# A change to a kernel

A Trainium2 kernel in raw Bass. Each change is traced through the code before it is run; then its result is given, and at the end why.

## The inputs

From the reference program:

~~~python
D_MODEL = 1024
BATCH = 1
SEQ = 256
DEPTH = 2
DEC_BATCH = 1
DEC_SEQ = 1024
PAST_LEN = 256
GRID_W = 64
EPS = 1e-6
ADA_CHUNKS = 6
DN_HEADS = 4
DN_DK = 128
DN_DV = 128
DN_CONV = 3
DN_CHUNK = 64
QK_WIDTH = DN_HEADS * DN_DK
V_WIDTH = DN_HEADS * DN_DV
POOL_WINDOWS = (2, 4, 8, 16)
POOL_GROUPS = 4
POOL_WIDTH = D_MODEL // 2
POOL_GW = POOL_WIDTH // POOL_GROUPS
OFF_Z = 2 * QK_WIDTH + V_WIDTH
OFF_AB = OFF_Z + V_WIDTH
OFF_POOL = OFF_AB + 4 * DN_HEADS
MIX0_IN = OFF_POOL + POOL_WIDTH
HY_WIDTH = D_MODEL
HY_ORDER = 2
HY_SHORT = 3
HY_EMB = 33
HY_BANDS = (HY_EMB - 1) // 2
HY_FFN = 64
HY_MAX_DECAY = math.log(1e-2) / 0.3
HY_MIN_DECAY = math.log(1e-2) / 1.5
FFN_HIDDEN = 2816
FFN_CONV = 3
kernel_name = 'hybrid_deltanet_pool_hyena_diffusion_step'
~~~

The reference program's inputs, by name, type and shape:

~~~text
x_prompt: float32 [1, 256, 1024]
x_sample: float32 [1, 1024, 1024]
state_l0_fwd: float32 [1, 4, 128, 128]
state_l0_bwd: float32 [1, 4, 128, 128]
c: float32 [1, 1024]
c_ctx: float32 [1024]
l0_ada_w: float32 [1024, 6144]
l0_ada_b: float32 [6144]
l0_norm1: float32 [1024]
l0_w_in: float32 [1024, 2576]
l0_dn_conv_w: float32 [3, 1536]
l0_dn_a_log: float32 [2, 4]
l0_dn_dt_bias: float32 [2, 4]
l0_dn_norm_w: float32 [128]
l0_pool_w: float32 [4, 128, 128]
l0_pool_scale: float32 [512]
l0_w_out: float32 [1024, 1024]
l0_norm2: float32 [1024]
l0_ffn_up: float32 [1024, 5632]
l0_ffn_conv_w: float32 [3, 3, 2816]
l0_ffn_conv_b: float32 [2816]
l0_ffn_down: float32 [2816, 1024]
l1_ada_w: float32 [1024, 6144]
l1_ada_b: float32 [6144]
l1_norm1: float32 [1024]
l1_w_in: float32 [1024, 3072]
l1_hy_short_w: float32 [3, 3072]
l1_hy_short_b: float32 [3072]
l1_hy_w1: float32 [33, 64]
l1_hy_b1: float32 [64]
l1_hy_w2: float32 [64, 64]
l1_hy_b2: float32 [64]
l1_hy_w3: float32 [64, 64]
l1_hy_b3: float32 [64]
l1_hy_w4: float32 [64, 4096]
l1_hy_freq: float32 [64]
l1_hy_bias: float32 [2, 1024]
l1_w_out: float32 [1024, 1024]
l1_norm2: float32 [1024]
l1_ffn_up: float32 [1024, 5632]
l1_ffn_conv_w: float32 [3, 3, 2816]
l1_ffn_conv_b: float32 [2816]
l1_ffn_down: float32 [2816, 1024]
final_norm: float32 [1024]
~~~

## The kernel

This version passes the check below. Parts that the changes do not touch are left out, as marked.

~~~python
import math
from contextlib import ExitStack
import concourse.bass as bass
import numpy as np
from concourse import mybir
F32 = mybir.dt.float32
F32R = mybir.dt.float32r
ALU = mybir.AluOpType
ACT = mybir.ActivationFunctionType
P = 128
D = 1024
KD = D // P
NS, NP_ = 1024, 256
N = NS + NP_
# ... lines 15 to 18 left out
HEADS = 4
# ... lines 20 to 46 left out
def constants():
    i = np.arange(P)
    r, c = i[:, None], i[None, :]
    sq = np.zeros((P, 8, P))
# ... lines 51 to 63 left out
    inv = np.zeros((4, N))
    for g, w in enumerate(WINDOWS):
        for a, n, _ in GROUPS:
# ... lines 67 to 81 left out
    lo, hi = math.log(1e-2) / 1.5, math.log(1e-2) / 0.3
# ... lines 83 to 116 left out
class Steps:
    def __init__(self, sem, names, rounds=1, before=0):
        self.sem, self.names, self.rounds, self.before = sem, list(names), rounds, before
# ... lines 120 to 122 left out
    def at(self, step, round_=0):
        return self.before + round_ * len(self.names) + self.index[step] + 1
    def end(self):
        return self.before + self.rounds * len(self.names)
    def did(self, step, round_=0):
        self.made += 1
        assert self.before + self.made == self.at(step, round_), (self.names, step, round_, self.made)
        return self.sem, 1
def build(nc, A, OUT):
    with ExitStack() as ctx:
        def sem(name):
            return ctx.enter_context(nc.semaphore(name))
        pieces = []
        PS = ctx.enter_context(nc.psum_tensor("PS", [P, 8, 512], F32))
        PSF = PS[:, :, :].rearrange("p b n -> p (b n)")
        class Region:
            def __init__(self, a, b):
                self.a, self.b = a, b
            def take(self, *shape, dtype=F32):
                n = math.prod(shape)
                self.a = -(-self.a // 8) * 8
                assert self.a + n <= self.b, (self.a, n, self.b)
                pieces.append(nc.alloc_sbuf_tensor_at(f"piece{len(pieces)}", [P, n], dtype, offset=BASE + 4 * self.a))
                v = pieces[-1][:, :]
                self.a += n
                if len(shape) == 2:
                    v = v.rearrange("p (a b) -> p a b", b=shape[1])
                if len(shape) == 3:
                    v = v.rearrange("p (a b c) -> p a b c", b=shape[1], c=shape[2])
                return v
            def half(self, *shape):
                v = self.take(*shape, dtype=F32R)
                return v, v.bitcast(F32)
        XT_AT, HT_AT, FIX_AT, W_AT = 0, KD * N, 3 * KD * N, 3 * KD * N + 1400
        XT = Region(XT_AT, HT_AT).take(KD, N)
        hr = Region(HT_AT, FIX_AT)
        (HH, HH32), (HL, HL32) = hr.half(KD, N), hr.half(KD, N)
# ... lines 160 to 162 left out
        ones = fix.take(P)
        MOD = fix.take(2, 48, 2)
        SCALE_A = fix.take(5, KD, 2)
        eps = fix.take(1)
# ... lines 167 to 169 left out
        def vec(name, i=0, n=1):
            return VC[:, VCOL[name] + i:VCOL[name] + i + n]
        def psum(bank, n):
            return PSF[:, bank * 512:bank * 512 + n]
# ... lines 174 to 179 left out
        def steps(name, names, rounds=1):
            handle, before = used.get(name) or (sem(name), 0)
            s = Steps(handle, names, rounds, before)
            used[name] = handle, s.end()
            everything.append(s)
            return s
# ... lines 186 to 190 left out
            def at(self, k):
                return self.sem, self.before + 16 * k
        def ended(eng, *which):
            for s in which:
                eng.wait_ge(s.sem, s.end())
# ... lines 196 to 239 left out
        def _(ve):
            ve.memset(VR, 0.0).then_inc(*ve0.did("zero_rows"))
            ve.memset(eps, EPS).then_inc(*ve0.did("eps"))
# ... lines 243 to 245 left out
            ve.wait_ge(ac0.sem, ac0.at("hi"))
            ve.tensor_tensor(CH[:, :, 2:4], CS, CH32[:, :, 0:2], ALU.subtract).then_inc(*ve00.did("lo"))
        @program("ac")
        def _(ac):
# ... lines 250 to 256 left out
            ac.activation(CH[:, :, 0:2], CS, ACT.Copy).then_inc(*ac0.did("hi"))
        def load_x(r, slots, pairs):
# ... lines 259 to 267 left out
                    eng.wait_ge(pe.sem, pe.at("hi", t - slots))
# ... lines 269 to 279 left out
            def low_channels(eng, t):
                eng.wait_ge(pe.sem, pe.at("lo", t))
                eng.tensor_copy(XT[:, 0:4, t * P:(t + 1) * P], PS[:, bank(t), :].rearrange("p (k t) -> p k t", t=P)).then_inc(*ve.did("lo", t))
            def high_channels(eng, t):
                eng.wait_ge(pe.sem, pe.at("hi", t))
                eng.activation(XT[:, 4:8, t * P:(t + 1) * P], PS[:, bank(t) + 1, :].rearrange("p (k t) -> p k t", t=P), ACT.Copy).then_inc(*ac.did("hi", t))
# ... lines 286 to 315 left out
        def _(ac):
            for n in range(NA):
# ... lines 318 to 320 left out
                ac.activation(AHI[n % 2][0], AW[n % RAWS], ACT.Copy).then_inc(*acA.did("hi", n))
# ... lines 322 to 324 left out
        def _(pe):
            pe.wait_ge(ve00.sem, ve00.at("lo"))
            for n in range(NA + 1):
                if n < NT:
                    x_turn(pe, n)
                if n < NA:
# ... lines 331 to 333 left out
                    for k in range(KD):
                        for w_n, w in enumerate((AHI, ALO)):
                            m = pe.matmul(PS[0:4, 2 + n % 2, :], CH[:, k, :], w[n % 2][0][:, k, :], start=k == 0 and w_n == 0, stop=k == KD - 1 and w_n == 1)
                    m.then_inc(*peA.did("rows", n))
                if n:
                    pe.wait_ge(veR.sem, veR.at("rows", n - 1))
                    for j in range(4):
                        c = (4 * (n - 1) + j) * 4
                        m = pe.transpose(PS[:, 4, c:c + 4], AR[(n - 1) % 2][0:4, j * P:(j + 1) * P], ident[0:4, 0:4])
                    m.then_inc(*peT0.did("turn", n - 1))
        @program("ve")
        def _(ve):
            for n in range(NA + 1):
                if n < NA:
                    ve.wait_ge(acA.sem, acA.at("hi", n))
# ... lines 349 to 351 left out
                if n:
# ... lines 353 to 355 left out
                    ve.tensor_copy(AR[(n - 1) % 2][0:4, :], PS[0:4, 2 + (n - 1) % 2, :]).then_inc(*veR.did("rows", n - 1))
                if 1 <= n <= NT:
                    x_low(ve, n - 1)
            ve.wait_ge(peT0.sem, peT0.end())
            ve.wait_ge(ac0.sem, ac0.at("cols1"))
            for layer in range(2):
                two = PS[:, 4, 192 * layer:192 * layer + 192].rearrange("p (m h j) -> p m h j", h=2, j=2)
                ve.tensor_tensor(MOD[:, layer], two[:, :, 0, :], bcast(vec(f"l{layer}_ada_b", 0, 48), 2), ALU.add).then_inc(*veM.did(f"hi{layer}"))
            ve.wait_ge(veM.sem, veM.at("hi1"))
            for layer in range(2):
                two = PS[:, 4, 192 * layer:192 * layer + 192].rearrange("p (m h j) -> p m h j", h=2, j=2)
# ... lines 367 to 374 left out
            for i in range(4):
                layer, second = divmod(i, 2)
                ve.tensor_tensor(SCALE_A[:, i], SCALE_A[:, i], bcast(vec(f"l{layer}_norm{second + 1}", 0, 8), 2),
                                 ALU.mult).then_inc(*veM.did(f"scale{i}"))
            ve.tensor_copy(SCALE_A[:, 4], bcast(vec("final_norm", 0, 8), 2)).then_inc(*veM.did("scale4"))
        prev = [pe0, ve0, ve00, ac0, peA, peT0, acA, veL, veR, veM] + x_steps
        LO_ON_VE = (2, 5, 7)
        def norm(prev, which, shift, early):
            r = Region(W_AT, W_AT + 7 * N)
            SQ = [r.take(N) for _ in range(2)]
            T = [r.take(N) for _ in range(4)]
            RS = r.take(N)
            ac = steps("ac_norm", ["sq"], KD)
            ac2 = steps("ac_norm_r", ["root"])
            ac3 = steps("ac_norm_m", sum([[f"s{k}", f"p{k}"] + ([] if k in LO_ON_VE else [f"hi{k}"]) for k in range(KD)], []))
            pe = steps("pe_norm", ["sum"], KD)
            ve = steps("ve_norm_r", ["inv"])
# ... lines 392 to 401 left out
            def _(eng):
                ended(eng, *prev)
                for k in range(KD):
                    eng.wait_ge(ac.sem, ac.at("sq", k))
                    for b, (a, n) in enumerate(CHUNKS):
                        m = eng.matmul(PS[:, b, 0:n], ones, SQ[k % 2][:, a:a + n], start=k == 0, stop=k == KD - 1)
                    m.then_inc(*pe.did("sum", k))
            @program("ac")
            def _(eng):
                ended(eng, *prev)
                for k in range(KD):
                    if k >= 2:
                        eng.wait_ge(pe.sem, pe.at("sum", k - 2))
                    eng.activation(SQ[k % 2], XT[:, k, :], ACT.Square).then_inc(*ac.did("sq", k))
                eng.wait_ge(pe.sem, pe.end())
                eng.activation(RS, psum(0, N), ACT.Sqrt, scale=1.0 / D, bias=eps).then_inc(*ac2.did("root"))
                early["ac"](eng)
                for k in range(KD):
                    eng.wait_ge(ve2.sem, ve2.at(f"p{k}"))
                    for (a, n, j), g in zip(GROUPS, "sp"):
                        dst = (HH[:, k] if k in LO_ON_VE else T[k % 4])[:, a:a + n]
                        eng.activation(dst, T[k % 4][:, a:a + n], ACT.Identity, bias=shift(k, j)).then_inc(*ac3.did(f"{g}{k}"))
                    if k not in LO_ON_VE:
                        eng.wait_ge(ac3.sem, ac3.at(f"p{k}"))
                        eng.activation(HH[:, k, :], T[k % 4], ACT.Copy).then_inc(*ac3.did(f"hi{k}"))
            @program("ve")
            def _(eng):
                eng.wait_ge(ac2.sem, ac2.at("root"))
                eng.reciprocal(RS, RS).then_inc(*ve.did("inv"))
                eng.wait_ge(ve.sem, ve.at("inv"))
# ... lines 432 to 450 left out
        def weight_ring(region, count):
# ... lines 452 to 454 left out
            class Ring:
# ... lines 456 to 462 left out
                        eng.wait_ge(self.ac.sem, self.ac.at("hi", i - 2))
# ... lines 464 to 466 left out
                def hi(self, eng, i, n=1024):
# ... lines 468 to 472 left out
                    eng.activation(HI[i % 2][0][:, 0:n], RAW[i % 2][:, 0:n], ACT.Copy).then_inc(*self.ac.did("hi", i))
# ... lines 474 to 476 left out
                    eng.wait_ge(self.ac.sem, self.ac.at("hi", i))
# ... lines 478 to 484 left out
        def product(eng, bank, weights, halves_of, first, last):
            wh, wl = weights
            xh, xl = halves_of
            for n_, (w, x) in enumerate(((wh, xh), (wh, xl), (wl, xh))):
                for b, (a, n) in enumerate(CHUNKS):
                    m = eng.matmul(PS[:, bank + b, 0:n], w, x[:, a:a + n], start=first and n_ == 0, stop=last and n_ == 2)
# ... lines 491 to 493 left out
        def mixer_even(before_norm, prev, h_ready, early):
            x_r = Region(XT_AT, HT_AT)
            PO, KT = x_r.take(HEADS, N), x_r.take(HEADS, N)
            r = Region(W_AT, ARENA)
            QT, VT = r.take(HEADS, N), r.take(HEADS, N)
            late = Region(r.a, r.a + 8712)
            ring_at = Region(r.a, r.a + 6144)
            r.a += 6144
            PADN = N + 4
            PAD, CV = r.take(PADN), r.take(PADN)
            POW, ABW = r.take(4, P), r.take(KD, 16)
            ABS, GG, BT, TA = r.take(NT, 16), r.take(NT, 8), r.take(NT, 8), r.take(NT, 8)
            DTB, ALOG = r.take(8), r.take(8)
            ABH, ABL = r.half(KD, 16), r.half(KD, 16)
            SQM, LVM = late.take(6, P), late.take(2, LEVELS, P)
            OT = Region(XT_AT, HT_AT).take(HEADS, N)
            top = Region(W_AT, W_AT + 2 * HEADS * N)
# ... lines 511 to 519 stand in the diff
            tiles = [("pool", g, POOL_AT + g * P) for g in range(4)]
            for kind, at in (("k", 512), ("q", 0), ("v", 1024), ("z", 1536)):
                tiles += [(kind, g, at + g * P) for g in range(HEADS)]
            n_t = len(tiles)
# ... lines 524 to 529 stand in the diff
            acB, poB = steps("ac_abw", ["hi"]), steps("po_abw", ["lo"])
            peAB = steps("pe_ab", ["ab"])
            ac = steps("ac_in0", ["s", "p"], n_t)
            acS = steps("ac_silu0", ["s", "p"], 12)
            veZ = steps("ve_zero0", ["pad", "upad"])
            ve_names, doubled = [], {}
            for g, w in enumerate(WINDOWS):
                doubled[g] = int(math.log2(w))
                ve_names += [f"pool{g}.d{i}" for i in range(doubled[g])] + [f"pool{g}.m{j}" for j in "sp"] + [f"pool{g}.u{j}" for j in "sp"]
# ... lines 539 to 541 left out
            def _(eng):
                ended(eng, *before_norm)
                for i, (kind, g, at) in enumerate(tiles):
                    ring.load(eng, i, w_in[:, :, at:at + P], (KD, P))
                    if i == 1:
                        ended(eng, *prev)
                        eng.dma_start(POW, A["l0_pool_w"].rearrange("g i o -> i g o")).then_inc(s_small, 16)
# ... lines 549 to 553 left out
                            eng.wait_ge(ve.sem, ve.at(f"pool{i - 2}.mp"))
                        eng.dma_start(INV, A["k_inv"][i - 1, :].partition_broadcast(P)).then_inc(s_inv, 16)
                for g in range(HEADS):
                    eng.wait_ge(ac.sem, ac.at("p", n_t - HEADS + g))
                    eng.dma_start(z_dram[g], (PAD, CV)[g % 2][:, 0:N]).then_inc(s_z[g % 2], 16)
            @program("pe")
            def _(eng):
                for i in range(n_t):
# ... lines 562 to 574 stand in the diff
                            m = eng.matmul(PS[:, 6, c * 16:(c + 1) * 16], x[:, k, c * P:(c + 1) * P], w[0][:, k, :],
                                           start=k == 0 and n_ == 0, stop=k == KD - 1 and n_ == 2)
                m.then_inc(*peAB.did("ab"))
# ... lines 578 to 583 stand in the diff
            def _(eng):
# ... lines 585 to 590 stand in the diff
                    if kind == "z":
                        if g < 2:
                            eng.wait_ge(acS.sem, acS.end())
                        else:
                            eng.wait_ge(s_z[g % 2], 16)
                    if kind == "pool" and g:
                        eng.wait_ge(ve.sem, ve.at(f"pool{g - 1}.up"))
                    if 5 <= i < 16:
                        eng.wait_ge(ve.sem, ve.at(f"conv{i - 5}.2"))
                    for a, n, j in GROUPS:
                        src = PSF[:, 1536 * (i % 2) + a:1536 * (i % 2) + a + n]
                        if kind == "pool":
                            at = GAP + a + GAP * j
                            m = eng.activation(UPAD[:, at:at + n], src, ACT.Copy)
                        elif kind == "z":
                            m = eng.activation((PAD, CV)[g % 2][:, a:a + n], src, ACT.Silu)
                        else:
                            at = 1 + a + 2 * j
                            m = eng.activation(PAD[:, at:at + n], src, ACT.Copy)
                        m.then_inc(*ac.did("sp"[j], i))
# ... lines 611 to 616 stand in the diff
            @program("po")
            def _(eng):
                ended(eng, *prev)
                for i in range(n_t):
                    if i >= 2:
                        ring.lo(eng, i)
                    if i == 4:
                        eng.wait_ge(acB.sem, acB.end())
                        eng.tensor_tensor(ABL[0], ABW, ABH[1], ALU.subtract).then_inc(*poB.did("lo"))
            @program("ve")
            def _(eng):
                ended(eng, *prev)
                eng.memset(PAD, 0.0).then_inc(*veZ.did("pad"))
                eng.memset(UPAD, 0.0).then_inc(*veZ.did("upad"))
                for g, w in enumerate(WINDOWS):
# ... lines 632 to 644 left out
                    for a, n, j in GROUPS:
                        at = GAP + a + GAP * j
                        eng.tensor_tensor(PO[:, g, a:a + n], src[:, at - w // 2:at - w // 2 + n], INV[:, a:a + n], ALU.mult)\
                            .then_inc(*ve.did(f"pool{g}.m{'sp'[j]}"))
                    eng.wait_ge(ve.sem, ve.at(f"pool{g}.mp"))
                    for a, n, j in GROUPS:
                        at = GAP + a + GAP * j
                        eng.tensor_tensor(PO[:, g, a:a + n], PO[:, g, a:a + n], UPAD[:, at:at + n], ALU.subtract)\
                            .then_inc(*ve.did(f"pool{g}.u{'sp'[j]}"))
                for i in range(12):
                    kind, g, _ = tiles[4 + i]
                    eng.wait_ge(ac.sem, ac.at("p", 4 + i))
                    if i:
                        eng.wait_ge(acS.sem, acS.at("p", i - 1))
                    for k in range(3):
                        wcol = vec("l0_dn_conv_w", 12 * k + pos[kind] + g)
                        src, dst = PAD[:, k:k + PADN - 2], CV[:, 1:PADN - 1]
                        if k:
                            eng.wait_ge(ve.sem, ve.at(f"conv{i}.{k - 1}"))
                            m = eng.scalar_tensor_tensor(dst, src, wcol, dst, ALU.mult, ALU.add)
# ... lines 665 to 723 stand in the diff
                eng.tensor_copy(ABS.rearrange("p t c -> p (t c)"), PS[:, 6, 0:160]).then_inc(*veG.did("copy"))
                eng.wait_ge(veG.sem, veG.at("copy"))
# ... lines 726 to 737 stand in the diff
                eng.scalar_tensor_tensor(GG, GG, -1.0, over(ALOG, NT), ALU.mult, ALU.mult).then_inc(*veG.did("ga"))
                eng.tensor_scalar(BT, BT, 1.0, None, ALU.add).then_inc(*veG.did("one"))
                eng.wait_ge(veG.sem, veG.at("one"))
                eng.reciprocal(BT, BT).then_inc(*veG.did("beta"))
            @program("po")
            def _(eng):
# ... lines 744 to 750 stand in the diff
            B = [{nm: buf(nm) for nm in ("L", "M0", "M1", "X", "Y", "R", "QK", "QD", "KD", "VB", "VN", "S")} for _ in range(2)]
            C = [{nm: late.take(4) for nm in ("gc", "gl", "eg", "egl", "cd", "nb")} for _ in range(2)]
            IT = NT
            LV = range(1, LEVELS)
            pn = ["gb", "gc", "kk", "qk", "kt", "vt", "xt"]
            for v in LV:
                pn += [f"r{v}"] + ([f"q{v}"] if v < LEVELS - 1 else []) + [f"u{v}"]
            pn += ["ks", "vn", "o", "ds"]
# ... lines 759 to 767 left out
            def chunk(it, d):
                first, count = (0, NS // P) if it < NS // P else (NS // P, NP_ // P)
# ... lines 770 to 773 left out
            def bank(d, b):
                return PS[:, 4 * d + b, :].rearrange("p (h t) -> p h t", t=P)
# ... lines 776 to 778 left out
            def _(eng):
                ended(eng, *part2)
# ... lines 781 to 786 left out
                for d, name in enumerate(("new_f", "new_b")):
                    eng.wait_ge(ve_d[d].sem, ve_d[d].end())
# ... lines 789 to 791 left out
            def _(eng):
                ended(eng, *part2)
                eng.wait_ge(s_mask, 32)
                def heads(d, b, f):
                    for hd in range(HEADS):
                        m = f(bank(d, b)[:, hd, :], hd)
                    return m
                for it in range(IT):
                    for d in DIRS:
# ... lines 801 to 804 left out
                        eng.matmul(PS[:, 4 * d, :], ones, bf["R"].rearrange("p h t -> p (h t)"), start=True, stop=True).then_inc(*pe.did("gb", it))
                        eng.matmul(PS[:, 4 * d + 3, 0:4], SQM[:, d, :], GG[:, chunk(it, d), 4 * d:4 * d + 4], start=True, stop=True).then_inc(*pe.did("gc", it))
                        cs = cols(it, d)
                        heads(d, 1, lambda o, hd: eng.matmul(o, KT[:, hd, cs], KT[:, hd, cs], start=True, stop=True)).then_inc(*pe.did("kk", it))
                        heads(d, 2, lambda o, hd: eng.matmul(o, KT[:, hd, cs], QT[:, hd, cs], start=True, stop=True)).then_inc(*pe.did("qk", it))
                    for d in DIRS:
# ... lines 811 to 813 left out
                        heads(d, 3, lambda o, hd: eng.transpose(o, KT[:, hd, cs], ident)).then_inc(*pe.did("kt", it))
                        eng.wait_ge(ve.sem, ve.at("gl", it))
                        eng.wait_ge(ac.sem, ac.at("eq", it))
                        heads(d, 0, lambda o, hd: eng.transpose(o, VT[:, hd, cs], ident)).then_inc(*pe.did("vt", it))
# ... lines 818 to 837 left out
                    for d in DIRS:
# ... lines 839 to 844 left out
                        heads(d, 3, lambda o, hd: eng.matmul(o, KT[:, hd, cs], bf["S"][:, hd, :], start=True, stop=True)).then_inc(*pe.did("ks", it))
# ... lines 846 to 859 left out
            def _(eng):
                ended(eng, *part2)
# ... lines 862 to 864 left out
                for it in range(IT):
                    for d in DIRS:
                        ve, bf, cc, c = ve_d[d], B[d], C[d], chunk(it, d)
                        tt(d, it, "gu", bf["R"], over(SQM[:, d, :], HEADS), bcast(GG[:, c, 4 * d:4 * d + 4], P), ALU.mult)
                    for d in DIRS:
                        pe, ve, bf, cc, c = pe_d[d], ve_d[d], B[d], C[d], chunk(it, d)
                        eng.wait_ge(pe.sem, pe.at("gc", it))
                        eng.tensor_copy(cc["gc"], PS[:, 4 * d + 3, 0:4]).then_inc(*ve.did("gc", it))
# ... lines 873 to 875 left out
                        tt(d, it, "tb", bf["QK"], bf["L"], over(SQM[:, 3 + 2 * d, :], HEADS), ALU.add)
                        tt(d, it, "tc", bf["L"], bf["L"], over(SQM[:, 2 + 2 * d, :], HEADS), ALU.add)
                        tt(d, it, "gl", cc["gl"], bank(d, 0)[:, :, LAST[d]], cc["gc"], ALU.subtract)
                    for d in DIRS:
# ... lines 880 to 892 left out
                        tt(d, it, "x", bf["X"], over(ident, HEADS), bf["M0"], ALU.subtract)
# ... lines 894 to 911 left out
                    for d in DIRS:
# ... lines 913 to 923 left out
                        if it == NS // P - 1:
# ... lines 925 to 934 left out
            def _(eng):
                ended(eng, *part2)
                eng.wait_ge(s_mask, 32)
                for it in range(IT):
                    for d in DIRS:
# ... lines 940 to 942 left out
                        eng.activation(bf["L"], bf["L"], ACT.Exp, scale=-1.0).then_inc(*ac.did("ea", it))
# ... lines 944 to 947 left out
                    for d in DIRS:
                        pe, ac, bf = pe_d[d], ac_d[d], B[d]
                        eng.wait_ge(pe.sem, pe.at("xt", it))
                        eng.activation(bf["Y"], bank(d, 3), ACT.Copy).then_inc(*ac.did("y", it))
                    for v in LV:
                        for d in DIRS:
                            pe, ac, bf = pe_d[d], ac_d[d], B[d]
                            eng.wait_ge(pe.sem, pe.at(f"r{v}", it))
                            eng.activation(bf["R"], bank(d, 0), ACT.Copy).then_inc(*ac.did(f"r{v}", it))
                    for d in DIRS:
                        pe, ac, bf = pe_d[d], ac_d[d], B[d]
                        eng.wait_ge(pe.sem, pe.at("vn", it))
                        eng.activation(bf["VN"], bank(d, 0), ACT.Copy).then_inc(*ac.did("vn", it))
            @program("po")
            def _(eng):
                eng.wait_ge(s_mask, 32)
                for it in range(IT):
                    for d in DIRS:
# ... lines 966 to 969 left out
                        eng.tensor_tensor(bf["M0"], bf["L"], over(LVM[:, d, 0, :], HEADS), ALU.mult).then_inc(*po.did("lm0", it))
                    for d in DIRS:
                        ac, po, bf = ac_d[d], po_d[d], B[d]
                        eng.wait_ge(ac.sem, ac.at("eq", it))
                        eng.tensor_tensor(bf["QD"], bf["QD"], QT[:, :, cols(it, d)], ALU.mult).then_inc(*po.did("qd", it))
                    for v in LV:
                        for d in DIRS:
# ... lines 977 to 981 left out
                            eng.tensor_tensor(bf[f"M{v % 2}"], bf["L"], over(LVM[:, d, v, :], HEADS), ALU.mult).then_inc(*po.did(f"lm{v}", it))
# ... lines 983 to 998 left out
            def _(eng):
                for i in range(HEADS):
                    eng.wait_ge(acH.sem, acH.at("sq", i))
                    if i == 0:
                        ended(eng, *part3)
                    if i >= 2:
                        eng.wait_ge(acH.sem, acH.at("root", i - 2))
# ... lines 1006 to 1009 left out
            def _(eng):
                ended(eng, *part3)
                eng.wait_ge(s_new, 32)
                for i in range(HEADS):
                    if i >= 2:
                        eng.wait_ge(peH.sem, peH.at("t", i - 2))
                    eng.activation(SQ2[i % 2], OT[:, i, :], ACT.Square).then_inc(*acH.did("sq", i))
                    eng.wait_ge(peH.sem, peH.at("t", i))
                    if i >= 2:
                        eng.wait_ge(veH.sem, veH.at("mul", i - 2))
                    eng.activation(RB2[i % 2], psum(3 * (i % 2), N), ACT.Sqrt, bias=eps, scale=1.0 / P).then_inc(*acH.did("root", i))
                for i in range(HEADS):
                    eng.wait_ge(veH.sem, veH.at("gate", i))
                    eng.activation(HH[:, i, :], OT[:, i, :], ACT.Copy).then_inc(*acHi.did("hi", i))
            @program("ve")
            def _(eng):
                ended(eng, *part3)
                eng.wait_ge(s_zb, 16)
                for i in range(HEADS):
                    eng.wait_ge(acH.sem, acH.at("root", i))
                    eng.reciprocal(RB2[i % 2], RB2[i % 2]).then_inc(*veH.did("inv", i))
                    eng.wait_ge(veH.sem, veH.at("inv", i))
                    eng.tensor_tensor(OT[:, i, :], OT[:, i, :], RB2[i % 2], ALU.mult).then_inc(*veH.did("mul", i))
                    eng.wait_ge(veH.sem, veH.at("mul", i))
                    eng.scalar_tensor_tensor(OT[:, i, :], OT[:, i, :], vec("l0_dn_norm_w"), ZT[:, i, :], ALU.mult, ALU.mult).then_inc(*veH.did("gate", i))
# ... lines 1035 to 1037 left out
                    eng.wait_ge(acHi.sem, acHi.at("hi", i))
# ... lines 1039 to 1048 left out
        def project(weight, region, w_free, prev, layer, x_back=None):
            ring = weight_ring(region, KD)
# ... lines 1051 to 1058 left out
            def _(eng):
                ended(eng, *prev)
                for i in range(KD):
# ... lines 1062 to 1067 left out
                    m.then_inc(*ring.pe.did("used", i))
# ... lines 1069 to 1078 left out
            def _(eng):
# ... lines 1080 to 1082 left out
                for i in range(KD):
                    eng.wait_ge(ring.pe.sem, ring.pe.at("used", i))
# ... lines 1085 to 1091 left out
        def conv_glu(layer, before_norm, prev, h_ready, early):
# ... lines 1093 to 1105 left out
            ring = weight_ring(r, len(items))
# ... lines 1107 to 1168 left out
            def _(eng):
                ended(eng, *prev)
                eng.wait_ge(veZ.sem, veZ.end())
                for i, (kind, j, m) in enumerate(items):
                    if kind == "a":
# ... lines 1174 to 1177 left out
                        eng.activation(inner, psum(0, NS).rearrange("p (r c) -> p r c", c=GRID_W), ACT.Copy).then_inc(*ac.did("grid", j))
                        eng.activation(PAD[:, GRID + 1:GRID + 1 + NP_], PSF[:, NS:N], ACT.Copy).then_inc(*ac.did("line", j))
# ... lines 1180 to 1182 left out
                    elif kind == "g":
                        ring.hi(eng, i + 2, size(i + 2))
                        eng.wait_ge(ve.sem, ve.at("hid", j))
                        eng.activation(HIDS[j % SLOTS][0][0], CV[j % 2], ACT.Copy).then_inc(*ac.did("hi", j))
# ... lines 1187 to 1194 left out
                        eng.wait_ge(ac.sem, ac.at("hi", j))
# ... lines 1196 to 1198 left out
            def _(eng):
                ended(eng, *prev)
                eng.memset(PAD, 0.0).then_inc(*veZ.did("pad"))
                for i, (kind, j, mp) in enumerate(items):
                    if kind == "a":
# ... lines 1204 to 1208 left out
                        for k in range(9):
                            w = vec(w_name, k * KH + j)
                            src = grid[:, k // 3:k // 3 + ROWS, k % 3:k % 3 + GRID_W]
                            if k == 0:
                                eng.tensor_scalar(acc, src, w, vec(b_name, j), ALU.mult, ALU.add).then_inc(*ve.did("grid0", j))
# ... lines 1214 to 1216 left out
                        for k in range(3):
                            w = vec(w_name, (3 + k) * KH + j)
                            src, dst = PAD[:, GRID + k:GRID + k + NP_], CV[j % 2][:, NS:N]
                            if k == 0:
                                eng.tensor_scalar(dst, src, w, vec(b_name, j), ALU.mult, ALU.add).then_inc(*ve.did("line0", j))
# ... lines 1222 to 1224 left out
                    elif kind == "g":
                        eng.wait_ge(ac.sem, ac.at("gelu", j))
                        eng.wait_ge(pe.sem, pe.at("used", i))
                        eng.tensor_tensor(CV[j % 2], CV[j % 2], psum(3, N), ALU.mult).then_inc(*ve.did("hid", j))
# ... lines 1229 to 1314 left out
        def mixer_hyena(before_norm, prev, h_ready, early):
# ... lines 1316 to 1331 left out
            ring = weight_ring(r, n_t)
# ... lines 1333 to 1386 left out
            def _(eng):
# ... lines 1388 to 1398 left out
                for n, (kind, f) in slots():
# ... lines 1400 to 1410 left out
                    if n % 4 == 1 and 5 <= n < 18:
                        c = (n - 5) // 4
                        if c:
                            eng.wait_ge(peF["p"].sem, peF["p"].at("tap1", 2 * c - 1))
                            eng.wait_ge(veF["p"].sem, veF["p"].at("bias", 2 * c - 1))
                            eng.wait_ge(acF["p"].sem, acF["p"].at("win1", 2 * c - 1))
                        else:
                            eng.wait_ge(acM.sem, acM.end())
                            eng.wait_ge(peM.sem, peM.end())
# ... lines 1420 to 1424 left out
            def _(eng):
                for n, (kind, f) in slots():
                    if n < n_t:
# ... lines 1428 to 1435 left out
                        m.then_inc(*ring.pe.did("used", n))
# ... lines 1437 to 1456 left out
                    if kind == "tap":
                        c, order = JOBS[f]
                        eng.wait_ge(s_c, 48 * (c + 1))
                        eng.wait_ge(acM.sem, acM.end())
# ... lines 1461 to 1486 left out
            def _(eng):
                ended(eng, *prev)
                eng.wait_ge(veZ.sem, veZ.end())
                for n, (kind, f) in slots():
                    if n < n_t:
                        eng.wait_ge(ring.pe.sem, ring.pe.at("used", n))
                        if n:
                            eng.wait_ge(veW.sem, veW.at("c2", n - 1))
                        for a, w, j in GROUPS:
                            at = 1 + a + 2 * j
                            eng.activation(PAD[:, at:at + w], PSF[:, a:a + w], ACT.Copy).then_inc(*acW.did("sp"[j], n))
                        ring.hi(eng, n + 2)
                    if n:
# ... lines 1500 to 1502 left out
                        eng.activation(STG, psum(3, N).rearrange("p (t c) -> p t c", c=P), ACT.Copy).then_inc(*acT.did("e", n - 1))
# ... lines 1504 to 1507 left out
                    if kind == "tap":
                        eng.wait_ge(s_c, 48 * (JOBS[f][0] + 1))
                        eng.wait_ge(s_k, 64)
                        eng.wait_ge(peM.sem, peM.end())
# ... lines 1512 to 1518 left out
                    if kind == "leaf":
                        for g in "sp":
                            for l in LEAVES[g]:
                                eng.wait_ge(peF[g].sem, peF[g].at(f"h{l}", f))
                                eng.activation(row(KB[g], 2 * l, 2), PS[:, small_bank(acF[g], f"h{l}", f), :], ACT.Copy).then_inc(*acF[g].did(f"h{l}", f))
                            eng.wait_ge(peF[g].sem, peF[g].at("hx", f))
                            eng.activation(KB[g][:, 2 * len(LEAVES[g]), :], PS[:, small_bank(acF[g], "hx", f), 0:HC], ACT.Copy).then_inc(*acF[g].did("hx", f))
# ... lines 1526 to 1531 left out
            def _(eng):
# ... lines 1533 to 1535 left out
                for n, (kind, f) in slots():
# ... lines 1537 to 1550 left out
                    if kind == "mlp":
                        bias = vec(f"l1_hy_b{f + 1}")[0:FFN64, :]
# ... lines 1553 to 1564 left out
                            eng.scalar_tensor_tensor(ARG[half], TMP[half], -TWO_PI_HI, ARG[half], ALU.mult, ALU.add).then_inc(*ve.did("hi", i))
                            eng.wait_ge(ve.sem, ve.at("hi", i))
# ... lines 1567 to 1571 left out
                    if kind == "tap":
                        order = JOBS[f][1]
                        for g in "sp":
                            ve, K, T, tn = veF[g], KB[g], TB[g], T_OF[g]
                            for b in range(tn):
                                eng.wait_ge(peF[g].sem, peF[g].at(f"tap{b}", f))
                                eng.wait_ge(acF[g].sem, acF[g].at(f"win{b}", f))
                                eng.tensor_tensor(row(K, 2 * b, 2), row(K, 2 * b, 2), PS[:, small_bank(ve, f"k{b}", f), :], ALU.mult).then_inc(*ve.did(f"k{b}", f))
                            eng.wait_ge(ve.sem, ve.at(f"k{tn - 1}", f))
                            eng.tensor_tensor(K[0:1, 0, :], K[0:1, 0, :], BIAS[0:1, order, :], ALU.add).then_inc(*ve.did("bias", f))
                            eng.wait_ge(ve.sem, ve.at("bias", f))
# ... lines 1583 to 1589 left out
            part1 = [ring.pe, ring.ac, ring.po, peT, acW, acT, veW, peM, veM_, acM] + [x[g] for x in (peF, acF, veF) for g in "sp"]
# ... lines 1591 to 1625 left out
            def _(eng):
# ... lines 1627 to 1653 left out
                for g in "sp":
                    eng.wait_ge(veC[g].sem, veC[g].end())
# ... lines 1656 to 1692 left out
            def _(eng):
                ended(eng, *part1)
                for rnd, (c, order) in enumerate(JOBS):
                    for g in "ps":
                        for l in LEAVES[g]:
                            eng.wait_ge(peC[g].sem, peC[g].at(f"i{l}", rnd))
                            eng.activation(row(TB2[g], 2 * l, 2), PS[:, bank_of(g, "i", l), :], ACT.Copy).then_inc(*acC[g].did(f"i{l}", rnd))
                    if order:
                        for half in range(2):
                            eng.wait_ge(peO.sem, peO.at(f"t{half}", c))
                            eng.activation(HH[:, 2 * c + half, :], psum(3 * half, N), ACT.Copy).then_inc(*acO.did(f"hi{half}", c))
# ... lines 1704 to 1707 left out
                            eng.activation(TURNED, psum(3 * half, N), ACT.Copy).then_inc(*acO.did(f"all{half}", c))
# ... lines 1709 to 1722 left out
            def _(eng):
# ... lines 1724 to 1736 left out
                def gate(g, last, scale):
# ... lines 1738 to 1741 left out
                    eng.scalar_tensor_tensor(row(dst, f, n), row(TB2[g], 0, n), scale, row(X, f, n), ALU.mult, ALU.mult).then_inc(*veC[g].did("gate", rnd))
# ... lines 1743 to 1758 left out
        before, early = prev, {}
# ... lines 1760 to 1762 left out
        before, early = prev, {}
# ... lines 1764 to 1766 left out
        def store(prev, final):
            r = Region(W_AT, ARENA)
            OR = [r.take(D) for _ in range(3)]
            SQ = [r.take(N) for _ in range(2)]
# ... lines 1771 to 1780 left out
            def _(eng):
                ended(eng, *prev)
                if final:
                    for k in range(KD):
                        eng.wait_ge(acn.sem, acn.at("sq", k))
# ... lines 1786 to 1788 left out
                    eng.wait_ge(ven.sem, ven.end())
# ... lines 1790 to 1797 left out
            def _(eng):
                if final:
                    eng.wait_ge(acr.sem, acr.at("root"))
                    eng.reciprocal(RS, RS).then_inc(*ven.did("inv"))
                    eng.wait_ge(ven.sem, ven.at("inv"))
                    for k in range(KD):
                        eng.scalar_tensor_tensor(XT[:, k, :], XT[:, k, :], vec("final_norm", k), RS, ALU.mult, ALU.mult).then_inc(*ven.did(f"m{k}"))
                for t in range(NT):
# ... lines 1806 to 1808 left out
                    eng.tensor_copy(OR[t % 3][:, 0:512], PS[:, (2 * t) % 8, :]).then_inc(*ve.did("lo", t))
            @program("ac")
            def _(eng):
                if final:
                    ended(eng, *prev)
                    for k in range(KD):
                        if k >= 2:
                            eng.wait_ge(pen.sem, pen.at("sum", k - 2))
                        eng.activation(SQ[k % 2], XT[:, k, :], ACT.Square).then_inc(*acn.did("sq", k))
# ... lines 1818 to 1820 left out
                    eng.wait_ge(pe.sem, pe.at("hi", t))
# ... lines 1822 to 1828 left out
                    eng.wait_ge(ac.sem, ac.at("hi", t))
# ... lines 1830 to 1870 left out
~~~

## The check

Each version is built for the chip and then run in the instruction-level simulator with its race detector on. The run must end, and the outputs must be finite and agree with the reference within bounds. A version can fail by a data race, a semaphore race, a deadlock, NaN or inf, wrong values, a read of memory that it has not written, or a refusal by the build. The simulator fills memory that was never written with NaN and refuses most reads of bytes that still belong to an earlier tile. The race detector takes semaphore waits and drains, with what follows from them, as order. Queue order serves between TensorE's matmuls and transposes, except in the row-tile case below; on another engine it does not order a compute instruction's write after an earlier compute instruction's read, whatever the distance. It also counts as data races, when nothing orders them, two engines on one PSUM bank and 32-partition quadrant, reads included; two matmuls from different row tiles of one tiling mode into one bank and quadrant; and two Pool instructions in which different Q7 cores both read or both write the same 16 partitions, the cores being counted from each operand's start partition. A wait on an engine's compute instruction covers its earlier compute instructions. Most reads of SBUF or PSUM bytes last written under another tensor's name are refused, padding included.

## Change 1, to the kernel above

~~~diff
--- before.py
+++ after.py
@@ -511,9 +511,7 @@
             GAP = 8
             WU = GAP + NS + GAP + NP_ + GAP
             UPAD, PA, PB, INV = top.take(WU), top.take(WU), top.take(WU), top.take(N)
-            h = Region(HT_AT, HT_AT + HEADS * N)
-            SQ = [h.take(N) for _ in range(2)]
-            RB = [h.take(N) for _ in range(2)]
+            SQ, RB = VT[:, 2, :], VT[:, 3, :]
             z_dram = nc.dram_tensor("z_gate", (HEADS, P, N), F32, kind="Internal").ap()
             s_z = [sem(f"z_stored{i}") for i in range(2)]
             w_in = A["l0_w_in"].rearrange("(k p) n -> p k n", p=P)
@@ -524,6 +522,10 @@
             dest = {"q": QT, "k": KT, "v": VT}
             pos = {"q": 0, "k": 4, "v": 8}
             ring = weight_ring(ring_at, n_t)
+            norm_tiles = [(KT, g, 1.0) for g in range(4)] + [(QT, g, float(P) ** -0.5) for g in range(4)]
+            N_L2, SUM = len(norm_tiles), 6 * 512
+            peN, veN = steps("pe_l2", ["s", "p"], N_L2), steps("ve_l2", ["inv", "mul"], N_L2)
+            acN, acR = steps("ac_l2", ["sq"], N_L2), steps("ac_l2r", ["s", "p"], N_L2)
             s_small, s_mask, s_inv = sem("mix0_small_landed"), sem("masks_landed"), sem("inv_landed")
             early.update(ac=lambda eng: [ring.hi(eng, i) for i in range(2)], po=lambda eng: [ring.lo(eng, i) for i in range(2)])
             pe = ring.pe
@@ -562,13 +564,25 @@
                     ring.ready(eng, i)
                     if i >= 2:
                         eng.wait_ge(ac.sem, ac.at("p", i - 2))
+                    n = i - 7
+                    if 0 <= n < N_L2:
+                        eng.wait_ge(acN.sem, acN.at("sq", n))
+                        if n:
+                            eng.wait_ge(acR.sem, acR.at("p", n - 1))
+                        for a in (0, 512):
+                            m = eng.matmul(PSF[:, SUM + a:SUM + a + 512], ones, SQ[:, a:a + 512], start=True, stop=True)
+                        m.then_inc(*peN.did("s", n))
                     wh, wl = ring.get(i, (KD, P))
                     for k in range(KD):
                         if i == 0:
                             h_ready(eng, k)
+                        if 0 <= n < N_L2 and k == KD // 2:
+                            eng.wait_ge(acR.sem, acR.at("s", n))
+                            eng.matmul(PSF[:, SUM:SUM + NP_], ones, SQ[:, NS:N], start=True, stop=True).then_inc(*peN.did("p", n))
                         m = product(eng, 3 * (i % 2), (wh[:, k, :], wl[:, k, :]), (HH[:, k], HL[:, k]), k == 0, k == KD - 1)
                     m.then_inc(*pe.did("used", i))
                 eng.wait_ge(poB.sem, poB.end())
+                eng.wait_ge(acR.sem, acR.end())
                 for c in range(NT):
                     for k in range(KD):
                         for n_, (x, w) in enumerate(((HH, ABH), (HL, ABH), (HH, ABL))):
@@ -578,6 +592,10 @@
             def silu(eng, i):
                 kind, g, _ = tiles[4 + i]
                 eng.wait_ge(ve.sem, ve.at(f"conv{i}.2"))
+                if i == 10:
+                    eng.wait_ge(peN.sem, peN.end())
+                if i == 11:
+                    eng.wait_ge(veN.sem, veN.end())
                 for a, n, j in GROUPS:
                     eng.activation(dest[kind][:, g, a:a + n], CV[:, 1 + a + 2 * j:1 + a + 2 * j + n], ACT.Silu).then_inc(*acS.did("sp"[j], i))
             @program("ac")
@@ -585,6 +603,13 @@
                 ended(eng, *prev)
                 eng.wait_ge(veZ.sem, veZ.end())
                 for i, (kind, g, _) in enumerate(tiles):
+                    if 0 <= i - 7 < N_L2:
+                        eng.wait_ge(peN.sem, peN.at("s", i - 7))
+                        if i > 7:
+                            eng.wait_ge(veN.sem, veN.at("mul", i - 8))
+                        eng.activation(RB[:, 0:NS], PSF[:, SUM:SUM + NS], ACT.Sqrt, bias=eps).then_inc(*acR.did("s", i - 7))
+                        eng.wait_ge(peN.sem, peN.at("p", i - 7))
+                        eng.activation(RB[:, NS:N], PSF[:, SUM:SUM + NP_], ACT.Sqrt, bias=eps).then_inc(*acR.did("p", i - 7))
                     if i == 16:
                         silu(eng, 11)
                     eng.wait_ge(pe.sem, pe.at("used", i))
@@ -611,6 +636,12 @@
                     ring.hi(eng, i + 2)
                     if 5 <= i < 16:
                         silu(eng, i - 5)
+                    if 0 <= i - 5 < N_L2:
+                        t, gg, _ = norm_tiles[i - 5]
+                        eng.wait_ge(acS.sem, acS.at("p", i - 5))
+                        if i > 5:
+                            eng.wait_ge(peN.sem, peN.at("p", i - 6))
+                        eng.activation(SQ, t[:, gg, :], ACT.Square).then_inc(*acN.did("sq", i - 5))
                     if i == 2:
                         eng.wait_ge(s_small, 64)
                         eng.activation(ABH[0], ABW, ACT.Copy).then_inc(*acB.did("hi"))
@@ -665,59 +696,44 @@
                         else:
                             m = eng.tensor_scalar(dst, src, wcol, None, ALU.mult)
                         m.then_inc(*ve.did(f"conv{i}.{k}"))
-            part1 = [pe, peAB, ac, acS, ve, ring.ac, ring.po, acB, poB]
-            peN = steps("pe_l2", ["t"], 12)
-            acN = steps("ac_l2", ["sq"], 8)
-            acR = steps("ac_l2r", ["root"], 8)
+                    if 0 <= i - 3 < N_L2:
+                        t, gg, scale = norm_tiles[i - 3]
+                        eng.wait_ge(acR.sem, acR.at("p", i - 3))
+                        eng.reciprocal(RB, RB).then_inc(*veN.did("inv", i - 3))
+                        eng.wait_ge(veN.sem, veN.at("inv", i - 3))
+                        eng.scalar_tensor_tensor(t[:, gg, :], RB, scale, t[:, gg, :], ALU.mult, ALU.mult).then_inc(*veN.did("mul", i - 3))
+            part1 = [pe, peAB, ac, acS, ve, ring.ac, ring.po, acB, poB, peN, veN, acN, acR]
+            peP = steps("pe_pool", ["t"], 4)
             acP = steps("ac_pool", ["p", "hi"], 4)
             poP = steps("po_pool", ["lo"], 4)
             acG = steps("ac_gate", ["exp_a", "ln", "sig", "a"])
-            veN = steps("ve_l2", ["inv", "mul"], 8)
             veG = steps("ve_gate", ["copy", "dt", "abs", "g", "ga", "one", "beta"])
-            norm_tiles = [(KT, g, 1.0) for g in range(4)] + [(QT, g, float(P) ** -0.5) for g in range(4)]
             a_cols = ABS.rearrange("p t (a b c) -> p t a b c", a=2, b=2)
             def pair(ap):
                 return ap.rearrange("p t (a c) -> p t a c", a=2)
             @program("pe")
             def _(eng):
-                for i in range(12):
-                    if i < 8:
-                        eng.wait_ge(acN.sem, acN.at("sq", i))
-                        if i == 0:
-                            ended(eng, *part1)
-                        if i >= 2:
-                            eng.wait_ge(acR.sem, acR.at("root", i - 2))
-                    else:
-                        eng.wait_ge(*((acR.sem, acR.at("root", i - 2)) if i < 10 else (acP.sem, acP.at("p", i - 10))))
+                ended(eng, *part1)
+                for i in range(4):
+                    if i >= 2:
+                        eng.wait_ge(acP.sem, acP.at("p", i - 2))
                     for b, (a, n) in enumerate(CHUNKS):
-                        lhs, rhs = (ones, SQ[i % 2]) if i < 8 else (POW[:, i - 8, :], PO[:, i - 8, :])
-                        m = eng.matmul(PS[:, 3 * (i % 2) + b, 0:n], lhs, rhs[:, a:a + n], start=True, stop=True)
-                    m.then_inc(*peN.did("t", i))
+                        m = eng.matmul(PS[:, 3 * (i % 2) + b, 0:n], POW[:, i, :], PO[:, i, a:a + n], start=True, stop=True)
+                    m.then_inc(*peP.did("t", i))
             @program("ac")
             def _(eng):
                 ended(eng, *part1)
-                for i in range(9):
-                    if i < 8:
-                        t, g, _ = norm_tiles[i]
-                        if i >= 2:
-                            eng.wait_ge(peN.sem, peN.at("t", i - 2))
-                        eng.activation(SQ[i % 2], t[:, g, :], ACT.Square).then_inc(*acN.did("sq", i))
-                    if i:
-                        eng.wait_ge(peN.sem, peN.at("t", i - 1))
-                        if i >= 3:
-                            eng.wait_ge(veN.sem, veN.at("mul", i - 3))
-                        eng.activation(RB[(i - 1) % 2], psum(3 * ((i - 1) % 2), N), ACT.Sqrt, bias=eps).then_inc(*acR.did("root", i - 1))
-                for g in range(4):
-                    eng.wait_ge(peN.sem, peN.at("t", 8 + g))
-                    eng.activation(PO[:, g, :], psum(3 * (g % 2), N), ACT.Identity, bias=0.0, scale=vec("l0_pool_scale", g)).then_inc(*acP.did("p", g))
-                    eng.wait_ge(acP.sem, acP.at("p", g))
-                    eng.activation(HH[:, 4 + g, :], PO[:, g, :], ACT.Copy).then_inc(*acP.did("hi", g))
                 eng.wait_ge(veG.sem, veG.at("abs"))
                 eng.activation(TA, TA, ACT.Exp, scale=-1.0).then_inc(*acG.did("exp_a"))
                 eng.wait_ge(acG.sem, acG.at("exp_a"))
                 eng.activation(TA, TA, ACT.Ln, bias=1.0).then_inc(*acG.did("ln"))
                 eng.activation(pair(BT), a_cols[:, :, :, 1, :], ACT.Exp, scale=-1.0).then_inc(*acG.did("sig"))
                 eng.activation(ALOG, ALOG, ACT.Exp).then_inc(*acG.did("a"))
+                for g in range(4):
+                    eng.wait_ge(peP.sem, peP.at("t", g))
+                    eng.activation(PO[:, g, :], psum(3 * (g % 2), N), ACT.Identity, bias=0.0, scale=vec("l0_pool_scale", g)).then_inc(*acP.did("p", g))
+                    eng.wait_ge(acP.sem, acP.at("p", g))
+                    eng.activation(HH[:, 4 + g, :], PO[:, g, :], ACT.Copy).then_inc(*acP.did("hi", g))
             @program("ve")
             def _(eng):
                 eng.wait_ge(peAB.sem, peAB.end())
@@ -726,12 +742,6 @@
                 eng.tensor_tensor(pair(GG), a_cols[:, :, :, 0, :], pair(over(DTB, NT)), ALU.add).then_inc(*veG.did("dt"))
                 eng.wait_ge(veG.sem, veG.at("dt"))
                 eng.scalar_tensor_tensor(TA, GG, -1.0, GG, ALU.mult, ALU.max).then_inc(*veG.did("abs"))
-                for i in range(8):
-                    t, g, scale = norm_tiles[i]
-                    eng.wait_ge(acR.sem, acR.at("root", i))
-                    eng.reciprocal(RB[i % 2], RB[i % 2]).then_inc(*veN.did("inv", i))
-                    eng.wait_ge(veN.sem, veN.at("inv", i))
-                    eng.scalar_tensor_tensor(t[:, g, :], RB[i % 2], scale, t[:, g, :], ALU.mult, ALU.mult).then_inc(*veN.did("mul", i))
                 eng.wait_ge(acG.sem, acG.at("a"))
                 eng.scalar_tensor_tensor(GG, GG, 0.0, TA, ALU.max, ALU.add).then_inc(*veG.did("g"))
                 eng.wait_ge(veG.sem, veG.at("g"))
@@ -744,7 +754,7 @@
                 for g in range(4):
                     eng.wait_ge(acP.sem, acP.at("hi", g))
                     eng.tensor_tensor(HL[:, 4 + g, :], PO[:, g, :], HH32[:, 4 + g, :], ALU.subtract).then_inc(*poP.did("lo", g))
-            part2 = [peN, acN, acR, acP, acG, veN, veG, poP]
+            part2 = [peP, acP, acG, veG, poP]
             places = [Region(HT_AT, HT_AT + HEADS * N), Region(HT_AT + KD * N, HT_AT + KD * N + HEADS * N), late]
             def buf(name):
                 return next(reg for reg in places if reg.a + 512 <= reg.b).take(HEADS, P)
~~~

### Trace

1. The diff, hunk by hunk.
   - SQ and RB change from two-slot buffers in the HT area to single rows, `VT[:, 2, :]` and `VT[:, 3, :]`.
   - norm_tiles moves up; N_L2 = 8 and SUM = 3072 (bank 6) are new. peN and acR become "s","p" per round; acN is "sq", veN is "inv","mul".
   - The PE tile loop gains a sum group for n = i - 7: 1024 columns into banks 6 and 7 before the products, 256 columns into bank 6 at k == 4. A wait on acR.end() goes before the ab matmuls (bank 6).
   - silu gains a wait on peN.end() at i == 10 and on veN.end() at i == 11.
   - The ACT tile loop gains two Sqrt into RB at its top for i = 7..14.
   - The same loop gains a Square into SQ after the silu for i = 5..12.
   - The VectorE conv loop gains a reciprocal and a multiply for i = 3..10. The separate norm pass goes from PE, ACT and VectorE; the pool matmuls get peP; ACT's gate work moves before its pool work. part1 and part2 change.
   - The old VectorE norm loop is removed, and part2 loses peN, acN, acR and veN, which part1 now carries.

2. Space and names of SQ and RB. Relative to W_AT, QT takes words 0..5119 and VT 5120..10239, so `VT[:, 2, :]` is 7680..8959 and `VT[:, 3, :]` is 8960..10239. Do UPAD, PA, PB and INV in `top` touch them? WU = 8 + 1024 + 8 + 256 + 8 = 1304, so the three pads end at 3912 and INV at 5192. INV reaches only VT row 0. The norm's RS sits at 6N = 7680, the same bytes as SQ, but ACT starts with `ended(eng, *prev)`. What `prev` contains is built in left-out lines, so that order rests on them.

3. Build-time counts. `did` asserts the order per Steps object. peN: for i = 7..14 PE emits s then p, 16 in total. acR: for the same i, s then p, 16. acN: i = 5..12, 8. veN: i = 3..10, inv then mul, 16. All agree with 8 rounds. n_t = 4 + 16 = 20, so every trip exists. Nothing in these counts stops the build.

4. PSUM placement. Products use `3 * (i % 2)` plus up to 2, hence banks 0..5; the sums use 6 and 7. Each sum matmul is 512 or 256 fp32 columns inside one bank, which meets the Trainium skill's one-bank rule under "The four PSUM rules". Does the "p" matmul on bank 6 meet ACT's read of it? `acR.at("s", n)` is waited on first, which closes that reuse. The ab matmuls wait for acR.end().

5. First trips, ACT at i = 5. It waits for used(5), copies into PAD, and runs silu(0), which waits for conv0.2. VectorE's trip 0 waits only for ac p(4), so it comes. Then the Square for i - 5 = 0 waits `acS.at("p", 0)`, just issued, and writes SQ; acN = 1. The `if i > 5` wait is skipped.

6. ACT at i = 6. The top block is off, since 6 - 7 = -1. It waits for used(6), which PE gives in its trip 6; there n = -1, so no sum waits stand in the way. silu(1) waits for conv1.2; VectorE's trip 1 needs ac p(5) and acS p(0), and both exist. Then `0 <= i - 5 < N_L2` holds with i - 5 = 1, and because i > 5 ACT executes `eng.wait_ge(peN.sem, peN.at("p", i - 6))`, that is, p of round 0: value 2 above `before`. The wait guards the single SQ buffer, still to be read by round 0's matmuls.

7. Who raises peN to 2? PE at i = 7, n = 0. It waits for acN sq(0), met, and n = 0 skips the acR p wait. It issues the two 512-column matmuls, and `.did("s", 0)` gives 1. It then runs the products for k = 0..3. At k == 4 comes `eng.wait_ge(acR.sem, acR.at("s", n))`, value 1 above `before`, and only after it the matmul carrying `.did("p", 0)`.

8. Who raises acR to 1? The only `acR.did("s", ...)` is in the top block of ACT's tile loop, under `0 <= i - 7 < N_L2`. Its first trip is i = 7: `eng.activation(RB[:, 0:NS], ...)...acR.did("s", i - 7)`. That instruction stands after everything of ACT's trip 6 in the same stream, including the wait of step 6. The loop therefore closes:
   - ACT, trip 6, waits for peN >= 2.
   - peN = 2 needs PE's trip 7 to pass acR >= 1.
   - acR = 1 needs ACT to reach trip 7.

9. Could something open the cycle? Does another engine increment peN or acR? No printed line does: VectorE increments veN, and Pool has only poB and the ring. Could ACT reach the Sqrt before the wait? The sequencer takes its stream in order, and the Trainium skill gives ScalarE a strict FIFO queue, so a later Sqrt cannot pass a blocked wait. Could earlier use of the name pe_l2 pre-fill the count? `at` adds `self.before`, so a reused semaphore only shifts both sides. Is the index perhaps one trip off in PE? PE has n = i - 7 for both parts, so p(0) is in trip 7, with no earlier "p". The cycle has no timing in it.

10. How far the others get. At the stop PE sits in trip 7 at k = 4. VectorE's conv trip 2 needs ac p(6), given in ACT's trip 6 before the Square, and acS p(1), given too, so conv2 runs; trip 3 then waits for ac p(7), which never comes. No engine can free the others.

11. The remaining places, briefly. silu(10) into VT row 2 waits for peN.end(), silu(11) into row 3 for veN.end(), so both scratch rows would be released before their real data. RB's reuse is held by `veN.at("mul", i - 8)`. The bank 6 and 7 rewrite at PE is held by `acR.at("p", n - 1)`. VectorE's in-place reciprocal is followed by a wait on inv. Removing the later norm pass leaves `ended(eng, *part1)` carrying all four norm step lists. None of these lines is reached past the first round.

12. Weighing. Before ACT's trip 6 the only new access is the Square of KT row 0 into SQ, ordered by acS p(0); no printed line suggests a race, a NaN or a refusal there. The circular wait of step 8 is certain on every schedule and is met first. The forecast is a deadlock in the first mixer's projection loop, with ScalarE held on peN "p" of round 0 and TensorE on acR "s" of round 0.

Verdict before the run: it deadlocks (chance of passing: 2 in 100).

### Result

The version deadlocked.

~~~text
DeadlockException: Deadlock detected!
simulate(): machine quiescent with 56 timeline(s) still parked — deadlock:
  core 0 I-22322: parked on SemWait { wait: SyncWait { sync_type: semaphore, id: 149, ant_name: Some("ac_in0"), wait_mode: sem_ge_imm, wait_value: Some(16), wait_reg: None }, receive_overhead_ns: 11 }
  core 0 I-2592: parked on SemWait { wait: SyncWait { sync_type: semaphore, id: 142, ant_name: Some("ac_l2r"), wait_mode: sem_ge_imm, wait_value: Some(1), wait_reg: None }, receive_overhead_ns: 29 }
~~~

## Trying a fix

Step 8 found this cycle. The printed `ac_l2r` >= 1 is TensorE's `acR.at("s", 0)`; `ac_in0` >= 16 is VectorE's wait for "p" of round 7 in step 10. Only two of 56 waits are printed, so ScalarE's on `pe_l2` is absent. Squaring one trip later breaks the cycle.

~~~diff
--- before.py
+++ after.py
@@ -637,10 +637,10 @@
                     if 5 <= i < 16:
                         silu(eng, i - 5)
-                    if 0 <= i - 5 < N_L2:
-                        t, gg, _ = norm_tiles[i - 5]
-                        eng.wait_ge(acS.sem, acS.at("p", i - 5))
-                        if i > 5:
-                            eng.wait_ge(peN.sem, peN.at("p", i - 6))
-                        eng.activation(SQ, t[:, gg, :], ACT.Square).then_inc(*acN.did("sq", i - 5))
+                    if 0 <= i - 6 < N_L2:
+                        t, gg, _ = norm_tiles[i - 6]
+                        eng.wait_ge(acS.sem, acS.at("p", i - 6))
+                        if i > 6:
+                            eng.wait_ge(peN.sem, peN.at("p", i - 7))
+                        eng.activation(SQ, t[:, gg, :], ACT.Square).then_inc(*acN.did("sq", i - 6))
                     if i == 2:
                         eng.wait_ge(s_small, 64)
~~~

Square n now runs in ScalarE's trip n + 6, after that trip's Sqrt pair, which already needed "p" of round n - 1. TensorE reads it in trip n + 7, so every wait points backwards. The trips are 6 to 13, still eight squares, and round 7's sums finish in trip 14, before silu(10). Space is unchanged. The remaining risk is a race in part 1 or the reordered gate work that the deadlock hid, some of it on left-out lines. Chance of passing: 87 in 100.

The patched version passed the check.

The run confirms that the patched loop ends with right values and no reported race; it was not run on a chip. The patch cures the fault and adds no order beyond moving the Square, giving up one trip of its lead over TensorE's sum. Two forecast phrases are too wide: "after that trip's Sqrt pair" fails for Square 0, as trip 6 has none, and "every wait points backwards" omits the peN and acR waits raised in the same-numbered trip. No printed line shows another place to mend.

## Why change 1 failed

The deciding rule is in the code: each engine takes its waits in order, and a wait never ends if its increment depends on something that the waiting engine issues later in its own stream. Before the change the sums formed a separate pass with two SQ slots, and a Square waited only for the matmuls two rounds back, whose own waits lay behind it. A chip would hang too.

The trace in hindsight. The forecast was right. Steps 6 to 8 decided it, and step 10's stopping point agrees with the run. The pass of the patched version, which keeps the placement of SQ over the norm's RS that step 2 left resting on the unprinted `prev`, shows that the checker accepts it, and likewise the bank 6 and 7 reuse and the scratch rows of step 11.

To carry over. When a pass is folded into a software-pipelined loop across engines, write down for each new wait the trip and the place in it where the other engine raises it, and check that nothing which that increment depends on is issued by the waiting engine after the wait. What the other engine needs only after the increment does no harm. A single buffer's reuse guard placed one trip too early can close such a cycle.
